# A change to a kernel

A Trainium2 kernel in raw Bass. Each change is traced through the code before it is run; then its result is given, and at the end why.

## The inputs

From the reference program:

~~~python
D_MODEL = 1024
BATCH = 1
SEQ = 256
DEPTH = 2
HEAD_DIM = 64
NSA_HEADS = 6
NSA_KV_GROUPS = 2
NSA_REP = NSA_HEADS // NSA_KV_GROUPS
N_BRANCH = 3
CMP_LEN = 32
CMP_STRIDE = 16
CMP_HIDDEN = 2 * HEAD_DIM
SEL_BLOCK = 64
SEL_TOP_N = 16
WINDOW = 512
NSA_Q_BLOCK = 32
MLA_HEADS = 5
MLA_Q_RANK = 256
MLA_KV_RANK = 128
MLA_NOPE_DIM = 64
MLA_ROPE_DIM = 32
MLA_V_DIM = 64
ATTN_Q_BLOCK = 128
RET_HEADS = 5
RET_CHUNK = 128
ROPE_THETA = 500000.0
PARTIAL_ROPE_DIM = HEAD_DIM // 4
RET_THETA = 10000.0
D_FF = 4 * D_MODEL
NORM_EPS = 1e-6
NEG_INF = -1e30
FORCE_SCORE = 1e9
NSA_Q_W = NSA_HEADS * HEAD_DIM
NSA_KV_W = NSA_KV_GROUPS * HEAD_DIM
NSA_GATE_W = NSA_HEADS * N_BRANCH
MLA_OUT_W = MLA_HEADS * MLA_V_DIM
RET_W = RET_HEADS * HEAD_DIM
MIX_WIDTH = NSA_Q_W + MLA_OUT_W + RET_W
IN_SIZES = (NSA_Q_W, NSA_KV_W, NSA_KV_W, NSA_KV_W, NSA_KV_W, NSA_KV_W, NSA_KV_W, NSA_GATE_W,
            MLA_Q_RANK, MLA_KV_RANK, MLA_ROPE_DIM, RET_W, RET_W, RET_W, RET_W)
CTX_LEN = 256
def setup_inputs(seed=0):
    out = dict(first_inputs(seed))
    for name, value in second_inputs(seed + 1).items():
        if name != "x":
            out[name + "_2"] = value
    return out
def setup_inputs(seed=0):
    import zlib
    import numpy as np
    out = dict(_drawn_inputs(seed))
    spreads = {}
    factors = {'ln1_gain': 2.784,
     'cmp_pos_k': 8.0,
     'mla_q_norm': 8.0,
     'mla_kv_norm': 8.0,
     'ret_gn_gain': 6.633,
     'final_gain': 2.807,
     'ctx_2': 3.464,
     'ab_b_ada_2': 8.0,
     'ab_norm_g_2': 8.0,
     'ab_conv_b_2': 8.0,
     'ab_ln_g_2': 8.0,
     'ab_ln_b_2': 8.0,
     'ab_q_norm_g_2': 8.0,
     'ab_k_norm_g_2': 8.0,
     'cd_b_ada_2': 8.0,
     'cd_norm_g_2': 7.008,
     'cd_rpb_2': 8.0}
    for name, (base, spread) in spreads.items():
        noise = np.random.default_rng([zlib.crc32(name.encode()), seed]).standard_normal(out[name].shape)
        drawn = base * np.exp(spread * noise) if base else spread * noise
        out[name] = __import__('jax').numpy.asarray(drawn.astype(out[name].dtype))
    for name, factor in factors.items():
        out[name] = (out[name] * factor).astype(out[name].dtype)
    return out
~~~

## The kernel

This version passes the check below. Parts that the changes do not touch are left out, as marked.

~~~python
from contextlib import ExitStack, contextmanager
import numpy as np
import concourse.bass as bass
from concourse import mybir
F32 = mybir.dt.float32
F32R = mybir.dt.float32r
I32 = mybir.dt.int32
ALU = mybir.AluOpType
ACT = mybir.ActivationFunctionType
AX = mybir.AxisListType
P = 128
D = 1024
KC = D // P
# ... lines 14 to 51 left out
D_HEADS, C_GROUPS = 8, 4
# ... lines 53 to 104 left out
def build_program(nc, dram, out):
    plan, first, first_part = slab_plan()
    with ExitStack() as ctx:
# ... lines 108 to 132 left out
        banks = ctx.enter_context(nc.psum_tensor("banks", [P, 8, BANK], F32))
# ... lines 134 to 306 left out
        def norm_programs(signals, hidden, tiles, scales, shifts=None, spare=None, load_rest=None, power=None, zeros=None,
                          behind=None):
            (squares_summed, norm_step, norm_rstd, scaled, scaled_too, x_turned, norm_high, norm_whole,
             norm_low) = signals
            T, per = len(tiles), len(scales)
            width = T * P
            span = width // per
            hi, lo = hidden
            mine = [n for n in range(T) if n % 2 == 0]
            others = [n for n in range(T) if n % 2 == 1]
# ... lines 317 to 381 left out
            def on_gpsimd(pool):
# ... lines 383 to 385 left out
                pool.wait_ge(squares_summed, T)
                here = rstd[:, ROW_RSTD:ROW_RSTD + T]
                step(nc.gpsimd.tensor_scalar(here, sums[:, 0:T], 1.0 / D, EPS, ALU.mult, ALU.add))
                last = nc.gpsimd.tensor_tensor(here, here, minus_half[:, 0:T], ALU.pow)
# ... lines 390 to 417 left out
            def on_tensor(pe):
                if load_rest is not None:
# ... lines 420 to 423 left out
                    for n, t in enumerate(tiles):
                        pe.wait_ge(x_tile_here[t], 16)
                        for c in range(KC):
                            mm = nc.tensor.transpose(turned(c)[:, n * P:(n + 1) * P], x[:, t, c * P:(c + 1) * P], ident[:])
                            if n == T - 1 and c == all_high(c) - 1:
# ... lines 429 to 503 left out
        def copy_out(engine, dst, src, scale=None, bias=None):
# ... lines 505 to 513 left out
        def ctx_rows(signals, c0=2, known=False):
            row_sums, row_rstd = sums[:, c0:c0 + 2], rstd[:, c0:c0 + 2]
            ctx_summed, ctx_step, ctx_rstd, ctx_scaled, ctx_scaled_too = signals
# ... lines 517 to 546 left out
        def ctx_chunks(signals, hidden, at, scale, shift, spare):
            ctx_turned, ctx_high, ctx_whole, ctx_low = signals
# ... lines 549 to 580 left out
        TURNED_SIGNALS = ("scores_ready", "max_ready", "probs_ready", "probs_scaled", "probs_turned", "turned_copied",
                          "values_ready", "dve_step", "y_ready", "high_ready")
        def turned_attention(signals, units, buffers, finish_vector, finish_scalar):
            probs, probsT, nmax, total, inverse = buffers
            n_units = len(units)
            HELD, TURNED = len(probs), len(probsT)
            S, T = 0, 4
            TURN, VALUES, SCALE = 3, 5, 2
            SUMS = 6
            (scores_ready, max_ready, probs_ready, probs_scaled, probs_turned, turned_copied,
             values_ready, dve_step, y_ready, high_ready) = signals
            def tensor_programs(pe):
                def scores(i):
# ... lines 594 to 597 left out
                    for r in range(n_rows):
                        for u in pair:
                            qT, kT, c0, n, _, _, _ = units[u]["rows"][r]
                            mm = nc.tensor.matmul(banks[:, S + u % 4, c0:c0 + n], qT, kT, start=True, stop=True)
                            if r == n_rows - 1:
                                mm.then_inc(scores_ready, 1)
                def turn(i):
# ... lines 605 to 607 left out
                    for c in range(units[i]["width"] // P):
                        mm = nc.tensor.transpose(banks[:, T + i % 2, c * P:(c + 1) * P],
                                                 probs[i % HELD][:, c * P:(c + 1) * P], ident[:])
                    mm.then_inc(probs_turned, 1)
                def values(i):
# ... lines 613 to 617 left out
                    for r in range(n_rows):
                        n_chunks = len(units[i]["rows"][r][4])
                        for c in range(n_chunks):
                            for u in pair:
                                _, _, c0, _, vs, _, out = units[u]["rows"][r]
                                mm = nc.tensor.matmul(out, vs[c], probsT[u % TURNED][:, c0 + c * P:c0 + (c + 1) * P],
# ... lines 624 to 642 left out
            def vector_programs(dve):
# ... lines 644 to 648 left out
                def find_max(i):
                    src = banks[:, S + i % 4, :]
# ... lines 651 to 654 left out
                def row_max(i, src, r):
                    _, _, c0, n, _, mask, _ = units[i]["rows"][r]
                    least = nmax[:, i % SUMS, r:r + 1]
# ... lines 658 to 660 left out
                    if m < n:
                        so_far = nmax[:, i % SUMS, r + 1:r + 2]
# ... lines 663 to 666 left out
                def invert(w):
                    dve.wait_ge(probs_ready, w + 1)
                    here = inverse[:, w % 3, 0:len(units[w]["rows"])]
                    return note(nc.vector.reciprocal(here, total[:, w % SUMS, 0:len(units[w]["rows"])]))
                def scale(w):
                    for r, (_, _, c0, n, _, _, _) in enumerate(units[w]["rows"]):
                        here = probs[w % HELD][:, c0:c0 + n]
                        last = nc.vector.tensor_scalar(here, here, inverse[:, w % 3, r:r + 1], None, ALU.mult)
# ... lines 675 to 693 left out
            def scalar_programs(act):
                def exponential(i):
# ... lines 696 to 700 left out
                    src = banks[:, S + i % 4, :]
                    for r, (_, _, c0, n, _, _, _) in enumerate(units[i]["rows"]):
                        last = nc.scalar.activation(probs[i % HELD][:, c0:c0 + n], src[:, c0:c0 + n], ACT.Exp,
                                                    scale=-1.0, bias=nmax[:, i % SUMS, r:r + 1],
                                                    accum_out=total[:, i % SUMS, r:r + 1])
                    last.then_inc(probs_ready, 1)
                def copy_turned(i):
# ... lines 708 to 711 left out
                    nc.scalar.copy(probsT[i % TURNED][:, 0:w], banks[:, T + i % 2, 0:w]).then_inc(turned_copied, 1)
# ... lines 713 to 725 left out
        def project_features(key, hidden, fgT, qT, kT, v_rows, silu_z, fourier_y, tables, spare, tanh_z, load_bias, mask_bias,
                             norm_of, ctx_norm, fourier, attention, n_units):
# ... lines 728 to 732 left out
            with stage("evacuated", "bias_here", "tables_here", "gates_here", "tanh_ready", "channels_ready",
# ... lines 734 to 738 left out
                    bias_masked, fourier_gated, fourier_high, *signals), nc.Block() as block:
                own_signals, signals = signals[0:len(TURNED_SIGNALS)], signals[len(TURNED_SIGNALS):]
                probs_ready = own_signals[TURNED_SIGNALS.index("probs_ready")]
                rows, chunks = ctx_rows(signals[0:5]), ctx_chunks(signals[5:9], hidden, SEQ, *ctx_norm, spare)
# ... lines 743 to 748 left out
                norm = norm_programs(signals[9:], hidden, *norm_of, spare=spare, behind=turn_first_gates)
# ... lines 750 to 776 left out
                tensor_programs, vector_programs, scalar_programs = attention(own_signals, fourier_vector, fourier_scalar)
# ... lines 778 to 803 left out
                def _(pe):
# ... lines 805 to 822 left out
                    begin_attention, attend = tensor_programs(pe)
# ... lines 824 to 855 left out
                    attend(turn_banks_free, beside)
                @block.scalar
                def _(act):
                    norm["scalar"](act)
                    def copy_products(s):
# ... lines 861 to 864 left out
                        if s == Q:
                            last = nc.scalar.activation(qT.rearrange("p (b f) s -> p b (f s)", b=2), at[:, 0:2, :],
                                                        ACT.Copy, scale=-HD ** -0.5)
                        if s == K:
                            for f in range(4):
                                last = nc.scalar.copy(kT[:, f, :], at[:, f, :])
# ... lines 871 to 893 left out
                    begin_attention, attend = scalar_programs(act)
# ... lines 895 to 903 left out
                    attend(copy_tokens)
                @block.vector
                def _(dve):
# ... lines 907 to 933 left out
                    begin_attention, attend = vector_programs(dve)
                    dve.wait_ge(bias_masked, TT * D_HEADS // 4)
                    begin_attention()
                    attend()
        def out_project(key, turned_y, tiles, gates=None, ctx_hidden=None, spare=None, attended=None, own_squares=None,
# ... lines 939 to 941 left out
            if attended is not None:
                gated_y, silu_z = attended
                gate_conv, high_conv, low_conv = last_conv
            y_hi, y_lo = turned_y
            ROWS_BANK = (4, 5, 2, 3)
            with stage("own_added", "own_squared", "own_step", "own_rstd", "gated", "tile_done", "turned_here", "gate_done", "high_ready",
                       "low_ready", "conv_gated", "conv_high", "conv_low", *CTX_ROW_SIGNALS, *CTX_SIGNALS) as (
                    own_added, own_squared, own_step, own_rstd, gated, tile_done, turned_here, gate_done, high_ready, low_ready,
                    conv_gated, conv_high, conv_low, *signals), nc.Block() as block:
                if beside:
                    rows = ctx_rows(signals[0:5], CTX_RSTD, True)
                    chunks = ctx_chunks(signals[5:9], ctx_hidden, 0, scales[:, 0, 1, :], ada[:, 0, 0:8, 1], spare)
# ... lines 954 to 961 left out
                def _(pe):
# ... lines 963 to 967 left out
                    def here(pe, q):
# ... lines 969 to 972 left out
                        elif q == 1:
                            pe.wait_ge(conv_low, 2)
# ... lines 975 to 993 left out
                def _(act):
# ... lines 995 to 997 left out
                        nc.scalar.copy(y_hi[:, 4 + g, :], gated_y[g]).then_inc(high_ready, 1)
                    if attended is None:
                        for g in range(4):
                            act.wait_ge(turned_here, g + 1)
                            nc.scalar.copy(y_hi[:, 2 * g:2 * g + 2, :], rows_turned(g)).then_inc(high_ready, 1)
# ... lines 1003 to 1010 stand in the diff
                            rows["scale_scalar"](act)
                        if beside and 2 <= q < 6:
                            for c in (2 * (q - 2), 2 * (q - 2) + 1):
                                chunks["high"](act, c)
                    split_ahead(split_hi, act, key)
# ... lines 1016 to 1037 left out
                def _(dve):
# ... lines 1039 to 1058 left out
                                                ALU.subtract).then_inc(low_ready, 1)
                    if attended is None:
                        for g in range(4):
                            dve.wait_ge(high_ready, g + 1)
                            nc.vector.tensor_tensor(y_lo[:, 2 * g:2 * g + 2, :], rows_turned(g),
                                                    y_hi[:, 2 * g:2 * g + 2, :].bitcast(F32),
# ... lines 1065 to 1076 stand in the diff
                            for g in range(4):
                                low(g)
                        if attended is not None and q == 3:
                            find_scales(1)
                        if beside and q == 1:
                            rows["scale_vector"](dve)
# ... lines 1083 to 1097 left out
                                                    ALU.mult).then_inc(gated, 1)
                            dve.wait_ge(gated, len(tiles) + i + 1)
                            src = mixed[:, t, cols]
                        nc.vector.tensor_tensor(x[:, t, cols], src, x[:, t, cols], ALU.add).then_inc(own_added, 1)
                    if own_squares is not None:
                        dve.wait_ge(own_rstd, 2)
# ... lines 1104 to 1113 stand in the diff
             turned_copied, values_ready, weighed, attend_step,
             aside_vector, aside_done) = signals
            def tensor_program(pe):
                def scores(i):
                    if i >= 3:
                        pe.wait_ge(probs_ready, i - 2)
                    pair = range(i, min(i + 2, n_units))
                    n_rows = len(units[i]["rows"])
# ... lines 1122 to 1128 stand in the diff
                    pe.wait_ge(probs_ready, i + 1)
                    if i >= 2:
                        pe.wait_ge(turned_copied, i - 1)
                    for c in range(units[i]["width"] // P):
                        mm = nc.tensor.transpose(banks[:, T + i % 2, c * P:(c + 1) * P],
                                                 probs[:, i % 3, c * P:(c + 1) * P], ident[:])
                    mm.then_inc(probs_turned, 1)
                def values(i):
                    pe.wait_ge(turned_copied, i + 1)
                    if i >= 2:
                        pe.wait_ge(weighed, i - 1)
                    for r, (_, _, c0, n, vs, _) in enumerate(units[i]["rows"]):
                        mm = accumulate(banks[:, O + i % 2, r * HD:(r + 1) * HD],
# ... lines 1142 to 1150 stand in the diff
                        turn(i - TURN)
                    if i >= VALUES:
                        values(i - VALUES)
                keep_busy(0, 4)
            def vector_program(dve):
                noted = [0]
                def note(instruction):
                    noted[0] += 1
                    instruction.then_inc(attend_step, 1)
                    return noted[0]
                def step_both(i, w):
# ... lines 1162 to 1168 stand in the diff
                        R = len(done["rows"])
                        here = inverse[:, w % 3, 0:R]
                        dve.wait_ge(probs_ready, w + 1)
                        inverted = note(nc.vector.reciprocal(here, total[:, w % SUMS, 0:R]))
                    if unit is not None:
                        last = row_max(i, unit, src, 0)
# ... lines 1175 to 1181 left out
                    if done is not None:
                        dve.wait_ge(attend_step, inverted)
                        dve.wait_ge(values_ready, w + 1)
                        for r in range(R):
                            last = done["weigh"](r, banks[:, O + w % 2, r * HD:(r + 1) * HD],
                                                 inverse[:, w % 3, r:r + 1])
                        last.then_inc(weighed, 1)
                def row_max(i, unit, src, r):
                    _, _, c0, n, _, mask = unit["rows"][r]
                    least = nmax[:, i % SUMS, r:r + 1]
# ... lines 1192 to 1194 left out
                    if m < n:
                        so_far = nmax[:, i % SUMS, r + 1:r + 2]
# ... lines 1197 to 1200 left out
                more = iter(()) if aside is None else aside(aside_vector, aside_done)
                for i in range(n_units + WEIGH):
                    step_both(i, i - WEIGH)
                    advance(more, 1)
                advance(more)
            def scalar_program(act):
                def exponential(i):
                    act.wait_ge(max_ready, i + 1)
                    if i >= 3:
# ... lines 1210 to 1216 stand in the diff
                                                    accum_out=total[:, i % SUMS, r:r + 1])
                    last.then_inc(probs_ready, 1)
                def copy_turned(i):
                    act.wait_ge(probs_turned, i + 1)
                    if i >= 2:
                        act.wait_ge(values_ready, i - 1)
                    w = units[i]["width"]
                    nc.scalar.copy(probsT[:, i % 2, 0:w], banks[:, T + i % 2, 0:w]).then_inc(turned_copied, 1)
                more = iter(()) if aside_scalar is None else aside_scalar(aside_vector, aside_done)
# ... lines 1226 to 1232 left out
        ATTEND_SIGNALS = ("scores_ready", "max_ready", "probs_ready", "inverted", "scaled_vector", "scaled_pool",
# ... lines 1234 to 1236 left out
        def attend_by_feature(signals, units, probs, probsT, finals, gate_chunk, aside, aside_scalar, next_key, burst,
                              first_here, rest_here, squares_here, banks_here):
            nmax, total, inverse = finals
            n_units = len(units)
            HELD, TURNED = len(probs), len(probsT)
            S, T = 0, 4
            SCALE, TURN, VALUES = 2, 3, 8
# ... lines 1244 to 1254 left out
            (scores_ready, max_ready, probs_ready, inverted, scaled_vector, scaled_pool,
             probs_turned, turned_copied, values_ready, gate_done, aside_vector, aside_done,
             variance_summed, variance_ready, roots_ready, spread_ready, roots_spread, rows_turned,
             groups_summed, kept) = signals
# ... lines 1259 to 1263 left out
            def tensor_program(pe):
                def scores(i):
# ... lines 1266 to 1268 left out
                    for r in range(n_rows):
                        for u in (i, i + 1):
                            qT, kT, c0, n, _, _ = units[u]["rows"][r]
                            mm = nc.tensor.matmul(banks[:, S + u % 4, c0:c0 + n], qT, kT, start=True, stop=True)
                            if r == n_rows - 1:
                                mm.then_inc(scores_ready, 1)
                def turn(i):
# ... lines 1276 to 1278 left out
                    for c in range(0, BANK, P):
                        mm = nc.tensor.transpose(banks[:, T + i % 2, c:c + P], probs[i % HELD][:, c:c + P], ident[:])
                    mm.then_inc(probs_turned, 1)
                def values(i):
# ... lines 1283 to 1286 left out
                    for r in range(len(units[i]["rows"])):
                        n_chunks = len(units[i]["rows"][r][4])
                        for c in range(n_chunks):
                            for u in pair:
                                _, _, c0, _, vs, out = units[u]["rows"][r]
                                mm = nc.tensor.matmul(out, vs[c], probsT[u % TURNED][:, c0 + c * P:c0 + (c + 1) * P],
# ... lines 1293 to 1314 left out
                for i in range(n_units + VALUES + 2):
                    if i % 2 == 1 and i + 1 < n_units:
# ... lines 1317 to 1319 left out
                        if i == 1:
                            squares_here(pe)
                            find_variance()
                            banks_here(pe)
# ... lines 1324 to 1339 left out
            def vector_program(dve):
# ... lines 1341 to 1355 left out
                def find_max(i):
                    src = banks[:, S + i % 4, :]
                    dve.wait_ge(scores_ready, i + 1)
                    for r, (_, _, c0, n, _, _) in enumerate(units[i]["rows"]):
                        last = nc.vector.tensor_reduce(nmax[:, i % SUMS, r:r + 1], src[:, c0:c0 + n], AX.X, ALU.min)
                    last.then_inc(max_ready, 1)
                def invert(w):
# ... lines 1363 to 1366 left out
                    nc.vector.reciprocal(inverse[:, w % SUMS, 0:n], total[:, w % SUMS, 0:n]).then_inc(inverted, 1)
                def scale(w):
                    dve.wait_ge(inverted, w + 1)
                    for r, (_, _, c0, n, _, _) in enumerate(units[w]["rows"]):
                        here = probs[w % HELD][:, c0:c0 + n]
                        last = nc.vector.tensor_scalar(here, here, inverse[:, w % SUMS, r:r + 1], None, ALU.mult)
                    last.then_inc(scaled_vector, 1)
                more = aside(aside_vector, aside_done, roots_spread)
# ... lines 1375 to 1394 left out
            def gpsimd_program(pool):
                pool.wait_ge(variance_ready, 1)
                nc.gpsimd.tensor_tensor(roots, roots, minus_half[:, 0:4], ALU.pow).then_inc(roots_ready, 1)
                for w in range(n_units):
                    if on_pool(w):
                        pool.wait_ge(inverted, w + 1)
                        for r, (_, _, c0, n, _, _) in enumerate(units[w]["rows"]):
                            here = probs[w % HELD][:, c0:c0 + n]
                            last = nc.gpsimd.tensor_tensor(
                                here, here, inverse[:, w % SUMS, r:r + 1].broadcast_to([P, n]), ALU.mult)
                        last.then_inc(scaled_pool, 1)
            def scalar_program(act):
                def exponential(i):
# ... lines 1408 to 1412 left out
                    src = banks[:, S + i % 4, :]
                    for r, (_, _, c0, n, _, _) in enumerate(units[i]["rows"]):
                        last = nc.scalar.activation(probs[i % HELD][:, c0:c0 + n], src[:, c0:c0 + n], ACT.Exp,
                                                    scale=-1.0, bias=nmax[:, i % SUMS, r:r + 1],
                                                    accum_out=total[:, i % SUMS, r:r + 1])
                    last.then_inc(probs_ready, 1)
                def copy_turned(i):
# ... lines 1420 to 1422 left out
                    nc.scalar.copy(probsT[i % TURNED], banks[:, T + i % 2, :]).then_inc(turned_copied, 1)
                more = aside_scalar(aside_vector, aside_done)
# ... lines 1425 to 1443 left out
        def rope_steps(dve, step, v, cos, sin, half, temps):
            T, H = v.shape[1], v.shape[2]
            shape = [P, T, H, half]
# ... lines 1447 to 1449 left out
            a, b, e, f = [t[:, 0:T * H * half].rearrange("p (t h d) -> p t h d", t=T, h=H) for t in temps]
# ... lines 1451 to 1459 left out
        def first_block(share_hidden):
            with ExitStack() as local:
# ... lines 1462 to 1469 left out
                nmax, total, inverse = (sb(n, [P, 6, 2]) for n in ("nmax", "total", "inverse"))
# ... lines 1471 to 1477 left out
                def mixers(layer, sb2, proj, qn, kvn, pos_of):
# ... lines 1479 to 1483 left out
                    probs, probsT = sb2("probs", [P, 3, 3 * P]), sb2("probsT", [P, 2, 3 * P])
# ... lines 1485 to 1512 left out
                    def next_low(*_):
# ... lines 1514 to 1516 left out
                                split_lo_piece(nc.vector, ("w_out", layer), q, i)
                                yield
                    def next_high(*_):
                        yield from (None,) * 5
                        for q in range(AHEAD):
# ... lines 1522 to 1529 stand in the diff
                    small_products(layer, turned_heads(proj, fT, k2, latents, qn, kvn), proj, latents, k2, flat, pos_of, kcT, vc, mla_q, mla_k, mla_v,
                                   cosT, sinT, four, gn_gain, head_mask, retain)
                pos_i = local.enter_context(nc.sbuf_tensor("pos_i", [P, TT], I32))
                pos = sb("pos", [P, TT])
                freqs = sb("freqs", [P, ROPE_N])
# ... lines 1535 to 1624 left out
        def scope(layer):
            with ExitStack() as local:
                yield lambda name, shape, dt=F32: local.enter_context(nc.sbuf_tensor(f"{name}_{layer}", shape, dt))
        def causal_unit(qT, kT, vs, causal, weigh, gates=None):
            return {"rows": [(qT[:, 0:P], kT[:, 0:P], 0, P, vs[0:1], causal[:, 0:P]),
                             (qT[:, P:2 * P], kT[:, 0:2 * P], P, 2 * P, vs, causal[:, P:3 * P])],
                    "width": 3 * P, "weigh": weigh, "gates": gates}
        def add_weigh(column):
            def weigh(t, product, inverse):
                here = mixed[:, t, column:column + HD]
                return nc.vector.scalar_tensor_tensor(out=here, in0=product, scalar=inverse, in1=here,
                                                      op0=ALU.mult, op1=ALU.add)
            return weigh
        def plain_weigh(column, tiles):
            def weigh(r, product, inverse):
                return nc.vector.tensor_scalar(mixed[:, tiles[r], column:column + HD], product, inverse, None, ALU.mult)
            return weigh
        def project_and_prepare(layer, hidden, widths, proj, four, cosT, sinT, gn_gain, branch, find_angles,
# ... lines 1643 to 1645 left out
            with stage("evacuated", "dve_step", "pool_step", "sums_ready", "rstd_ready", "tanh_ready", "gain_here",
                       "cond_tanh", "angles_ready", "angles_turned", "tile_done", *NORM_SIGNALS) as (
                    evacuated, dve_step, pool_step, sums_ready, rstd_ready, tanh_ready, gain_here, cond_tanh,
                    angles_ready, angles_turned, tile_done, *signals), nc.Block() as block:
                norm = norm_programs(signals, hidden, *norm_of, load_rest=load_rest, zeros=zeros)
# ... lines 1651 to 1703 left out
                def _(pool):
                    norm["gpsimd"](pool)
                    step = InOrder(pool, pool_step)
# ... lines 1707 to 1793 left out
        def small_products(layer, turning, proj, latents, k2, flat, pos_of, kcT, vc, mla_q, mla_k, mla_v, cosT, sinT, four, gn_gain,
# ... lines 1795 to 1806 left out
            with stage("latents_turned", "latents_here", "tokens_turned", "heads_turned", "heads_copied",
# ... lines 1808 to 1813 left out
                    cmp_values_ready, *signals), nc.Block() as block:
# ... lines 1815 to 1821 left out
                retain_sync, retain_tensor, retain_vector, retain_scalar, retain_gpsimd = retain(
                    signals, {"heads": heads_here, "keys": keys_here, "values": values_here})
# ... lines 1824 to 2001 left out
                    copy_heads(5)
                    keep_adapted(act, ("ada_small", layer), 0, 7, adapted(1)).then_inc(row_kept, 1)
                    retain_scalar(act)
                @block.gpsimd
                def _(pool):
                    retain_gpsimd(pool)
# ... lines 2008 to 2014 stand in the diff
            jobs = [(t, pair) for t in range(TT) for pair in range(3)]
            s, p = (four[:, i, 3 * P:3 * P + N * N_CMP].rearrange("p (j n) -> p j n", j=N) for i in range(2))
            pT = mixed[0:NG, 2, 0:NSA_G * P]
            s4 = s.rearrange("p (t a) n -> p t a n", t=TT)
            p4 = p.rearrange("p (t a) n -> p t a n", t=TT)
            by_group = four[:, 0, 3 * P:3 * P + N * N_CMP]
            SCORES, TURNED, VALUES = 7, 7, 3
# ... lines 2022 to 2033 left out
                return banks[:, 1 + t, 0:W]
            def by_head(a):
                return a.rearrange("p (h d) -> p h d", h=RET_H)
            def table(m):
                return m[:, :].rearrange("p (t n) -> p t n", t=TT)[:, :, 0:N_CMP].unsqueeze(2).broadcast_to(
# ... lines 2039 to 2049 stand in the diff
                    load_const(sp, x[:, TT:2 * TT, :], dram["ctx"])
            def tensor_program(pe):
                def scores_of(h):
                    qT, kT = heads[h]
                    nc.tensor.matmul(banks[:, 1 + h, 0:SEQ], kT[:, 0:P], qT[:, 0:SEQ], start=True, stop=True)
                    nc.tensor.matmul(banks[:, 1 + h, SEQ:SEQ + P], kT[:, P:SEQ], qT[:, P:SEQ],
# ... lines 2056 to 2063 left out
                def turn_heads(g):
                    if g >= 3:
                        pe.wait_ge(mla_copied, g - 2)
                    for j, src in enumerate(groups[g][0]):
                        mm = nc.tensor.transpose(banks[0:src.shape[-1], HEADS[g % 3], j * P:(j + 1) * P], src, ident[:])
                    mm.then_inc(mla_turned, 1)
# ... lines 2070 to 2073 left out
                for j, (t, pair) in enumerate(jobs):
                    mm = nc.tensor.matmul(banks[:, SCORES, j * NSA_G * N_CMP:(j + 4) * NSA_G * N_CMP],
# ... lines 2076 to 2088 left out
                pe.wait_ge(mix_kept, 1)
# ... lines 2090 to 2097 left out
                turn_conditions(adapted(2), banks[:, ADA_TURNED, 16:32]).then_inc(mix_turned, 1)
                for g in range(3, len(groups)):
                    turn_heads(g)
                attend_tensor(pe)
            def vector_program(dve):
# ... lines 2103 to 2108 left out
                step(nc.vector.tensor_tensor(s4, banks[:, SCORES, 0:N * N_CMP].rearrange(
# ... lines 2110 to 2126 left out
                nc.vector.tensor_copy(pT, banks[0:NG, TURNED, 0:NSA_G * P]).then_inc(cmp_probs_copied, 1)
                for t in range(TT):
                    dve.wait_ge(squared, t + 1)
                    nc.vector.tensor_reduce(kept_sums[:, t * RET_H:(t + 1) * RET_H], by_head(sq[:, t, :]), AX.X,
                                            ALU.add).then_inc(sums_ready, 1)
                dve.wait_ge(cmp_values, 1)
# ... lines 2133 to 2142 stand in the diff
                    last = nc.vector.tensor_tensor(
                        by_head(o[:, t, :]), by_head(retained(t)),
                        rstd[:, t * RET_H:(t + 1) * RET_H].unsqueeze(2).broadcast_to([P, RET_H, HD]), ALU.mult)
                step(last)
                nc.vector.tensor_tensor(o, o, proj[:, 0:TT, RG0:RG0 + W], ALU.mult).then_inc(retained_ready, 1)
                dve.wait_ge(mix_turned, 1)
                add_biases(0, 3 * layer + 1, banks[:, ADA_TURNED, 0:32], 2)
                attend_vector(dve)
            def scalar_program(act):
                act.wait_ge(shifted, 1)
                nc.scalar.activation(p, s, ACT.Exp).then_inc(exp_ready, 1)
                keep_adapted(act, ada_key, 0, ADA, adapted(2)).then_inc(mix_kept, 1)
# ... lines 2155 to 2157 left out
                for g, (_, copies) in enumerate(groups):
                    act.wait_ge(mla_turned, g + 1)
                    for copy in copies:
                        last = copy(nc.scalar, banks[:, HEADS[g % 3], :])
                    last.then_inc(mla_copied, 1)
                attend_scalar(act)
            def gpsimd_program(pool):
                step = InOrder(pool, pool_step)
# ... lines 2166 to 2170 left out
        def feed_forward(layer, sb2, hidden, norm_of, ctx_hidden):
# ... lines 2172 to 2185 left out
            with stage("relu_ready", "square_ready", "high_ready", "u_ready", "tile_done", "weights_here", "weights_half",
# ... lines 2187 to 2190 left out
                    gained_squared, two_step, product_ready, two_rstd, kept, gates_out, *signals), nc.Block() as block:
                rows = ctx_rows(signals[0:5], CTX_RSTD)
                norm = norm_programs(signals[5:], hidden, *norm_of, power=-1)
# ... lines 2194 to 2410 left out
        def project_and_norm(key, turned_y, tiles, gate, gain, squares, last_chunk, last_fourier):
# ... lines 2412 to 2414 left out
            with stage("gain_here", "gated", "added", "tile_done", "squared", "pool_step", "rstd_ready", "gained",
                       "left_normed", "right_normed", "y_gated", "y_high", "y_low", "fourier_gated", "fourier_high",
                       "fourier_low") as (
                    gain_here, gated, added, tile_done, squared, pool_step, rstd_ready, gained,
# ... lines 2419 to 2460 left out
                def _(pool):
                    step = InOrder(pool, pool_step)
# ... lines 2463 to 2508 left out
        def second_block(shared_hidden, free_shared):
            with ExitStack() as local:
# ... lines 2511 to 2518 left out
                with scope("ab") as sb2:
# ... lines 2520 to 2528 left out
                    conv_y = mixed[:, :, 0:BANK]
# ... lines 2530 to 2561 left out
                    tanh_y = proj[:, :, BANK:2 * BANK]
                    def finish_conv(vector_step, scalar_step, roots_spread):
                        dve = nc.vector
                        dve.wait_ge(roots_spread, 1)
                        for c in range(4):
                            dve.tensor_tensor(conv_y[:, c, :], conv_y[:, c, :], rstd_rows,
# ... lines 2568 to 2574 stand in the diff
                            yield
                            dve.wait_ge(vector_step, n + 1)
# ... lines 2577 to 2585 stand in the diff
                                take_low(c - 1)
                                yield
                    def gate_conv(c):
                        return nc.vector.scalar_tensor_tensor(out=conv_y[:, c, :], in0=conv_y[:, c, :], scalar=0.25,
                                                              in1=silu_z[c], op0=ALU.mult, op1=ALU.mult)
                    def take_high(c):
                        return nc.scalar.copy(y_hi[:, c, :], conv_y[:, c, :])
                    def take_low(c):
                        return nc.vector.tensor_tensor(y_lo[:, c, :], conv_y[:, c, :], y_hi[:, c, :].bitcast(F32),
                                                       ALU.subtract)
                    def finish_conv_scalar(vector_step, scalar_step):
                        yield
                        for c in range(4):
                            nc.scalar.wait_ge(vector_step, c + 1)
                            nc.scalar.activation(tanh_y[:, c, :], conv_y[:, c, :], ACT.Tanh,
                                                 scale=ln_cols[:, 8 + c:9 + c],
# ... lines 2602 to 2608 stand in the diff
                    def attention(signals, rooms, *here):
                        return attend_by_feature(signals, units, [proj[:, t, 0:BANK] for t in range(4)],
                                                 [mixed[:, t, BANK:2 * BANK] for t in range(4)] + rooms, sums2,
                                                 gate_chunk, finish_conv, finish_conv_scalar, "ab_out",
                                                 ("cd_turn", turn_row, "cd_heads", head_rows), *here)
                    project_and_convolve("ab_in", hidden, proj, uT, conv_w, conv_b, head_gains, axial, gained, gain_cols,
                                         ln_cols, silu_z, conv_y, head_groups, head_rows,
                                         ((0, 1), [sc[0][0]], [sh[0][0]]), attention)
                    out_project("ab_out", turned_y, (0, 1, 2, 3), [gate_rows[:, v, :] for v in range(2)],
                                attended=(gated_y, silu_z[4:8]), last_conv=(gate_conv, take_high, take_low),
# ... lines 2619 to 2621 left out
                with scope("cd") as sb2:
                    y_fourier = mixed[:, 3, :].rearrange("p (f s) -> p f s", s=SEQ)
                    qT, silu_z = sb2("qT", [P, D_HEADS // 2, SEQ]), sb2("silu_z", [P, KC, SEQ])
                    kT, v_rows = sb2("kT", [P, D_HEADS // 2, 2 * SEQ]), sb2("v_rows", [P, 4, BANK])
# ... lines 2626 to 2653 left out
                    for k in range(D_HEADS // 2):
                        for t in own:
                            for h in (2 * k, 2 * k + 1):
                                lanes = slice(h % 2 * HD, (h % 2 + 1) * HD)
                                vs = [v_rows[:, t2, h * HD:(h + 1) * HD] for t2 in range(4)]
                                units.append({"rows": [(qT[lanes, k, t * P:(t + 1) * P], kT[lanes, k, :], 0, BANK, vs,
# ... lines 2660 to 2696 left out
                    with scope("cd") as sb3:
# ... lines 2698 to 2702 left out
                        probs = [x[:, t, half * BANK:(half + 1) * BANK] for t in (2, 3) for half in range(2)]
                        probsT = [fgT[:, 2 * i:2 * i + 2, :].rearrange("p g s -> p (g s)") for i in range(2)] + [
                            spare[:].rearrange("p a s -> p (a s)"), sb3("probsT", [P, BANK])[:]]
                        def attention(signals, vector_too, scalar_too):
                            def both_vector(dve, i, values_ready, y_ready, high_ready):
                                finish_vector(dve, i, values_ready, y_ready, high_ready)
                                vector_too(dve, i)
                            def both_scalar(act, i, y_ready, high_ready):
                                finish_scalar(act, i, y_ready, high_ready)
                                scalar_too(act, i)
                            return turned_attention(signals, units, (probs, probsT) + sums2, both_vector, both_scalar)
                        project_features("cd_in", hidden, fgT, qT, kT, v_rows, silu_z, y_fourier, tables, spare, tanh_z,
                                         load_bias, mask_bias, (own, [sc[1][0]], [sh[1][0]]), (sc[1][1], sh[1][1]),
                                         (gate_fourier, high_fourier, low_fourier), attention, len(units))
# ... lines 2717 to 2743 left out
        def project_and_convolve(key, hidden, proj, uT, conv_w, conv_b, head_gains, axial, gained, gain_cols,
                                 ln_cols, silu_z, conv_y, head_groups, head_rows, norm_of, attention):
# ... lines 2746 to 2754 left out
            H = B_HEADS + B_KV
            HEADS_A_PART = 8
            squares_in_order = [t * H + h for heads in (range(B_HEADS), range(B_HEADS, H)) for t in range(4) for h in heads]
            with stage("evacuated", "tanh_ready", "glu_ready", "zeroed", "tap_done", "weights_here", "weights_half",
                       "tables_here", "sums_ready", "pool_step", "z_tanh", "z_ready", "mean_ready", "ln_here", "centred",
# ... lines 2760 to 2763 left out
                    tables_here, sums_ready, pool_step, z_tanh, z_ready, mean_ready, ln_here, centred, squared,
                    chunk_done, taps_summed, head_roots_ready, own_scaled, context_scaled, heads_step, heads_rotated,
                    heads_turned, heads_copied, heads_copied_too, row_kept, squares_added, *signals), \
# ... lines 2767 to 2769 left out
                own_signals, signals = signals[0:len(ATTEND_SIGNALS)], signals[len(ATTEND_SIGNALS):]
                norm = norm_programs(signals, hidden, *norm_of, spare=spare)
# ... lines 2772 to 2780 left out
                attend_sync, attend_tensor, attend_vector, attend_gpsimd, attend_scalar = attention(
# ... lines 2782 to 2802 left out
                def _(pool):
                    norm["gpsimd"](pool)
                    zero_pads(uT, zeroed)
                    step = InOrder(pool, pool_step)
# ... lines 2807 to 2870 left out
                def _(pe):
# ... lines 2872 to 2882 left out
                    attend_tensor(pe)
                @block.scalar
                def _(act):
# ... lines 2886 to 2938 left out
                    for half in range(2):
                        c = slice(2 * half, 2 * half + 2)
                        nc.scalar.activation(mixed[:, c, BANK:2 * BANK], conv_y[:, c, :],
# ... lines 2942 to 2949 left out
                    attend_scalar(act)
                @block.vector
                def _(dve):
# ... lines 2953 to 3004 left out
                    nc.vector.scalar_tensor_tensor(out=conv_y[:, :, SEQ:2 * SEQ], in0=ctx, scalar=2.0 / BANK,
                                                   in1=ada_rows[:, 2 * D:3 * D].rearrange("p (c s) -> p c s", c=4),
                                                   op0=ALU.mult, op1=ALU.add).then_inc(centred, 1)
                    nc.vector.scalar_tensor_tensor(out=conv_y[:, :, 0:SEQ], in0=own, scalar=2.0 / BANK,
                                                   in1=conv_y[:, :, 0:SEQ], op0=ALU.mult, op1=ALU.add).then_inc(centred, 1)
# ... lines 3010 to 3019 left out
                    attend_vector(dve)
# ... lines 3021 to 3124 left out
def _layout(a):
# ... lines 3126 to 3131 left out
    d["positions"] = np.ascontiguousarray(np.asarray(a["positions"]).reshape(TT, P).T)
# ... lines 3133 to 3176 left out
~~~

## The check

Each version is built for the chip and then run in the instruction-level simulator with its race detector on. The run must end, and the outputs must be finite and agree with the reference within bounds. A version can fail by a data race, a semaphore race, a deadlock, NaN or inf, wrong values, a read of memory that it has not written, or a refusal by the build. The simulator fills memory that was never written with NaN and refuses most reads of bytes that still belong to an earlier tile.

## Change 1, to the kernel above

~~~diff
--- before.py
+++ after.py
@@ -1003,8 +1003,9 @@
                     for q in range(8):
                         split_own(split_hi, act, key, q)
                         if attended is not None and q == 1:
-                            act.wait_ge(conv_gated, 1)
-                            high_conv(3).then_inc(conv_high, 1)
+                            for c in (2, 3):
+                                act.wait_ge(conv_gated, c - 1)
+                                high_conv(c).then_inc(conv_high, 1)
                             for g in range(4):
                                 high(g)
                         if beside and q == 1:
@@ -1065,12 +1066,13 @@
                                                     ALU.subtract).then_inc(low_ready, 1)
                     for q in range(8):
                         if attended is not None and q == 0:
-                            gate_conv(3).then_inc(conv_gated, 1)
+                            for c in (2, 3):
+                                gate_conv(c).then_inc(conv_gated, 1)
                             gate(1)
                             gate(3)
-                            low_conv(2).then_inc(conv_low, 1)
-                            dve.wait_ge(conv_high, 1)
-                            low_conv(3).then_inc(conv_low, 1)
+                            for c in (2, 3):
+                                dve.wait_ge(conv_high, c - 1)
+                                low_conv(c).then_inc(conv_low, 1)
                         split_own(split_lo, dve, key, q)
                         if attended is not None and q == 1:
                             split_lo(dve, key, 1)
@@ -1104,10 +1106,11 @@
                         nc.vector.tensor_scalar(mixed[:, 1, :], x[:, 1, :], own_root[:, 1:2], None, ALU.mult)
         FIRST_ATTEND_SIGNALS = ("scores_ready", "max_ready", "probs_ready", "probs_turned", "turned_copied",
                                 "values_ready", "weighed", "attend_step", "aside_vector", "aside_done")
-        def attend(signals, units, buffers, aside, aside_scalar, banks_here):
+        def attend(signals, units, buffers, aside, aside_scalar, first_banks_here,
+                   other_banks_here):
             probs, probsT, nmax, total, inverse = buffers
             n_units = len(units)
-            S, T, O = 0, 4, 6
+            SCORES, T, O = (0, 3, 1, 2), 4, 6
             TURN, VALUES, WEIGH = 2, 4, 5
             SUMS = 6
             (scores_ready, max_ready, probs_ready, probs_turned,
@@ -1122,7 +1125,7 @@
                     for r in range(n_rows):
                         for u in pair:
                             qT, kT, c0, n, _, _ = units[u]["rows"][r]
-                            mm = nc.tensor.matmul(banks[:, S + u % 4, c0:c0 + n], qT, kT, start=True, stop=True)
+                            mm = nc.tensor.matmul(banks[:, SCORES[u % 4], c0:c0 + n], qT, kT, start=True, stop=True)
                             if r == n_rows - 1:
                                 mm.then_inc(scores_ready, 1)
                 def turn(i):
@@ -1142,9 +1145,11 @@
                                         [(probsT[:, i % 2, c0 + c * P:c0 + (c + 1) * P], v)
                                          for c, v in enumerate(vs)])
                     mm.then_inc(values_ready, 1)
-                banks_here(pe)
+                first_banks_here(pe)
                 scores(0)
                 for i in range(n_units + VALUES):
+                    if i == 1:
+                        other_banks_here(pe)
                     if i % 2 == 1 and i + 1 < n_units:
                         scores(i + 1)
                     if TURN <= i < n_units + TURN:
@@ -1162,7 +1167,7 @@
                     unit = units[i] if i < n_units else None
                     done = units[w] if w >= 0 else None
                     gates = None if done is None else done.get("gates")
-                    src = banks[:, S + i % 4, :]
+                    src = banks[:, SCORES[i % 4], :]
                     if unit is not None:
                         dve.wait_ge(scores_ready, i + 1)
                     if done is not None:
@@ -1210,7 +1215,7 @@
                         act.wait_ge(probs_turned, i - 2)
                     if i >= SUMS:
                         act.wait_ge(weighed, i - SUMS + 1)
-                    src = banks[:, S + i % 4, :]
+                    src = banks[:, SCORES[i % 4], :]
                     for r, (_, _, c0, n, _, _) in enumerate(units[i]["rows"]):
                         last = nc.scalar.activation(probs[:, i % 3, c0:c0 + n], src[:, c0:c0 + n], ACT.Exp,
                                                     scale=-1.0, bias=nmax[:, i % SUMS, r:r + 1],
@@ -1522,8 +1527,8 @@
                             for i in range(PIECES):
                                 split_hi_piece(nc.scalar, ("w_out", layer), q, i)
                                 yield
-                    def attention(signals, banks_here):
-                        return attend(signals, units, (probs, probsT, nmax, total, inverse), next_low, next_high, banks_here)
+                    def attention(signals, *banks_here):
+                        return attend(signals, units, (probs, probsT, nmax, total, inverse), next_low, next_high, *banks_here)
                     def retain(signals, here):
                         return compress_and_retain(signals, layer, proj, fT, kcT, vc, cmp_add, cmp_keep, branch, decay, four,
                                                    groups, here, attention)
@@ -2008,7 +2013,7 @@
         RETAIN_SIGNALS = ("cmp_scores", "retain_step", "shifted", "exp_ready", "cmp_probs_ready", "cmp_probs_turned",
                           "cmp_probs_copied", "cmp_values", "ret_scores", "faded_ready", "ret_values", "squared",
                           "sums_ready", "rstd_ready", "pool_step", "mix_kept", "mix_turned", "mla_turned",
-                          "mla_copied", "retained_ready", *FIRST_ATTEND_SIGNALS)
+                          "mla_copied", "values_gated", "retained_ready", *FIRST_ATTEND_SIGNALS)
         def compress_and_retain(signals, layer, proj, fT, kcT, vc, cmp_add, cmp_keep, branch, decay, four, groups, here,
                                 attention):
             N, NG = NSA_H * TT, NSA_H * N_CMP
@@ -2039,11 +2044,13 @@
                     [P, TT, NSA_H, N_CMP])
             (cmp_scores, retain_step, shifted, exp_ready, cmp_probs_ready, cmp_probs_turned, cmp_probs_copied,
              cmp_values, ret_scores, faded_ready, ret_values, squared, sums_ready, rstd_ready,
-             pool_step, mix_kept, mix_turned, mla_turned, mla_copied, retained_ready, *signals) = signals
-            def banks_here(pe):
+             pool_step, mix_kept, mix_turned, mla_turned, mla_copied, values_gated, retained_ready, *signals) = signals
+            def first_banks_here(pe):
                 pe.wait_ge(mla_copied, 4)
+                pe.wait_ge(values_gated, 1)
+            def other_banks_here(pe):
                 pe.wait_ge(retained_ready, 1)
-            attend_tensor, attend_vector, attend_scalar = attention(signals, banks_here)
+            attend_tensor, attend_vector, attend_scalar = attention(signals, first_banks_here, other_banks_here)
             def sync_program(sp):
                 load_behind(sp, ada_key, 1)
                 if layer == 0:
@@ -2133,10 +2140,11 @@
                 gates = branch[:, 0, :].rearrange("p (t h b) -> p t h b", t=TT, h=NSA_H)[:, :, :, 0]
                 for g in range(NSA_G):
                     here = slice(g * 3, (g + 1) * 3)
-                    nc.vector.tensor_tensor(
+                    last = nc.vector.tensor_tensor(
                         mixed[:, 0:TT, g * 3 * HD:(g + 1) * 3 * HD].rearrange("p t (h d) -> p t h d", h=3),
                         banks[:, VALUES + g, 0:NSA_H * HD].rearrange("p (t h d) -> p t h d", t=TT, h=3),
                         gates[:, :, here].unsqueeze(3).broadcast_to([P, TT, 3, HD]), ALU.mult)
+                last.then_inc(values_gated, 1)
                 dve.wait_ge(rstd_ready, 1)
                 o = mixed[:, 0:TT, D - W:D]
                 for t in range(TT):
@@ -2568,7 +2576,7 @@
                                               ALU.mult).then_inc(vector_step, 1)
                             yield
                         for c in range(4):
-                            y, n = conv_y[:, c, :], 4 + 3 * c
+                            y, n = conv_y[:, c, :], (4, 7, 10, 12)[c]
                             dve.wait_ge(scalar_step, c + 1)
                             dve.tensor_scalar(y, y, ln_cols[:, c:c + 1], ln_cols[:, 4 + c:5 + c], ALU.mult,
                                               ALU.add).then_inc(vector_step, 1)
@@ -2577,9 +2585,11 @@
                             dve.scalar_tensor_tensor(out=y, in0=tanh_y[:, c, :], scalar=1.0, in1=y, op0=ALU.add,
                                                      op1=ALU.mult).then_inc(vector_step, 1)
                             yield
-                            if c < 3:
+                            if c < 2:
                                 dve.wait_ge(vector_step, n + 2)
                                 gate_conv(c).then_inc(vector_step, 1)
+                                yield
+                            else:
                                 yield
                             if c in (1, 2):
                                 dve.wait_ge(scalar_step, 4 + c)
@@ -2602,7 +2612,7 @@
                                                  bias=ln_cols[:, 12 + c:13 + c]).then_inc(scalar_step, 1)
                             yield
                         yield from (None,) * 3
-                        for c in range(3):
+                        for c in range(2):
                             nc.scalar.wait_ge(vector_step, 4 + 3 * (c + 1))
                             take_high(c).then_inc(scalar_step, 1)
                             yield from (None,) * 4
~~~

### Trace

1. Hunks in order, without judgement.
 - `out_project`, scalar: `high_conv(2)` joins `high_conv(3)`; semaphores `conv_gated`, `conv_high`.
 - `out_project`, vector: `gate_conv(2)` is added, and `low_conv(2)` now waits on `conv_high`.
 - `attend`: two bank callbacks replace one. `S + u % 4` becomes `SCORES[u % 4]` with (0, 3, 1, 2), in the matmul, `step_both` and `exponential`. `other_banks_here(pe)` runs at `i == 1`.
 - `attention` in `first_block`: passes `*banks_here`.
 - `RETAIN_SIGNALS`: new `values_gated`, set on the last gating multiply.
 - `finish_conv` and `finish_conv_scalar`: gate and high cover two chunks instead of three; the table of `n` is (4, 7, 10, 12).

2. `conv_gated` and `conv_high` counts. The vector engine issues `gate_conv(2)` (`conv_gated` 1) and `gate_conv(3)` (2). Scalar waits `c - 1`: 1 before `high_conv(2)`, 2 before `high_conv(3)`. It then raises `conv_high` to 1 and 2. Vector waits 1 before `low_conv(2)` and 2 before `low_conv(3)`. Each wait has one increment source, in one queue's order. `low_conv(2)` also reads `conv_y` written by `gate_conv(2)` on its own engine. The Trainium skill's VectorE page warns that the pipeline drain does not make such a read safe without a semaphore; here the path gate, `conv_gated`, high, `conv_high`, low supplies one.

3. Can this cross-wait lock? Vector stops at `conv_high` 1 before its `split_own(..., 0)`. Scalar must pass `split_own(split_hi, act, key, 0)` to reach `q == 1`. The old code had the same stop, with vector waiting for `conv_high` 1 from scalar's `q == 1`. `gate(1)` and `gate(3)` are still issued ahead of that stop, and `high(g)` still follows the conv part on scalar. No new edge points backwards.

4. Does TensorE read chunk 2 of `y_hi` too early, now that it is written in this block? The printed wait is `pe.wait_ge(conv_low, 2)` at `q == 1`. Before the change `conv_low` 1 belonged to chunk 2 and 2 to chunk 3, so that wait already had to guard the low part of chunk 2. It now also covers the high part, since low follows high. The product loop itself is left out; a read of high chunk 2 ahead of that wait is not visible.

5. Are the operands of `gate_conv(2)` still intact in the later block? `conv_y[:, 2, :]` is `mixed[:, 2, 0:512]`. `out_project` later uses `mixed[:, t, cols]` as the destination of its gated product, on vector, after these instructions. That product needs TensorE results that wait for `conv_low` 2, so scalar's read in `high_conv(2)` has finished. `silu_z[2]` has no printed writer in this block; chunk 3 sits in the same list.

6. `vector_step` by hand. The multiplies give 1 to 4.
 - c=0, n=4: affine 5, wait 5, combine 6, wait 6, gate 7.
 - c=1, n=7: affine 8, combine 9, gate 10.
 - c=2, n=10: affine 11, wait 11, combine 12, no gate.
 - c=3, n=12: affine 13, wait 13, combine 14.

 The table (4, 7, 10, 12) agrees. Scalar's high waits are `4 + 3 * (c + 1)`: 7 and 10, exactly the two gates.

7. `scalar_step`: four tanh steps give 4, high 0 gives 5, high 1 gives 6. Vector's `wait_ge(scalar_step, 4 + c)` for c=1 asks 5 before `take_low(0)`, and for c=2 asks 6 before `take_low(1)`. Both are reached. The removed third high was counted only by nothing printed here. The `else: yield` keeps the c=2 pace equal to before; c=3 gains one yield at the end with no work behind it.

8. Names and arity in the attention change. `RETAIN_SIGNALS` inserts `values_gated` between `mla_copied` and `retained_ready`; the unpacking inserts it in the same place. `attend` takes seven arguments and receives five plus two. Printed uses of `S` in `attend` are all three replaced. The tuple named `SCORES` is local to `attend`, and `SCORES = 7` stays local to `compress_and_retain`.

9. Which old contents do the first scores meet? Units 0 and 1 go to banks 0 and 3; units 2 and 3 to banks 1 and 2. Bank 3 was `VALUES + 0`, read by the vector gating at g=0; bank 4 by g=1. `values_gated` rises on the g=1 instruction only. Is g=0 complete by then? The PSUM page gives VectorE a strict FIFO queue, and the VectorE page says an op does not start until the pipe of the one before is empty, except for instructions not held. Both are in one queue and read the same quadrants, with PSUM input and output quadrants unchanged; the g=0 reads lie ahead in the stream. That closes bank 3. It matters because the PSUM page makes overlap on one bank and quadrant an error.

10. Bank 0: `pe.wait_ge(mla_copied, 4)` is kept in `first_banks_here`, so every group it covered is still covered ahead of both score pairs. The value of `HEADS` is left out. The set of score banks is still 0 to 3, and every use formerly excluded by that wait remains excluded.

11. Banks 1 and 2 hold `retained(t)`, read by vector until `retained_ready`. In the loop, i=0 issues no scores, and `turn` starts at 2. At i=1, `other_banks_here(pe)` waits `retained_ready` 1 before `scores(2)` writes banks 1 and 2. The order of the two lines is right.

12. Could vector's `add_biases` read of `ADA_TURNED` now overlap early scores? It comes after `retained_ready` on vector, so the old wait did not order it against banks 0 to 3 either; a bank there would have raced already. Banks 4 and up are touched only after `probs_ready`, which needs vector to be inside `attend_vector`. The order holds.

13. Reuse: `scores(4)` waits `probs_ready` 2, so units 0 and 1 are exponentiated before banks 0 and 3 are rewritten; `scores(6)` waits 4 for banks 1 and 2. The map is one-to-one modulo 4, and vector and scalar index it the same way. `keep_busy(0, 4)` runs after the last values.

14. Deadlock by `values_gated`? Vector reaches the gating after `cmp_values` and earlier products, all queued on TensorE ahead of `attend_tensor`; `mix_turned` is too. `rstd_ready` comes from GpSimd. No vector wait before `retained_ready` needs the scores.

15. Weighing: counts agree, and every moved bank has a wait. The riskiest new access is the write of bank 3 by `scores(0)`, closed by `pe.wait_ge(values_gated, 1)`; second is TensorE's read of `y_hi` chunk 2, closed by `conv_low` 2 with its loop unseen. The forecast is that the version passes.

Verdict before the run: it passes the check (chance of passing: 86 in 100).

### Result

The version passed the check.

## Why change 1 passed

A near version deadlocked:

~~~text
DeadlockException: Deadlock detected!
simulate(): machine quiescent with 8 timeline(s) still parked — deadlock:
  Core 0: DVE waits for an instruction of its own.
  Core 0: DVE is stuck at I-10232 (TensorScalarPtr, kernel.py:2585): aside_vector_9 (Sem192) is 13 and must be >= 14. DVE I-10232 (TensorScalarPtr, kernel.py:2585) would add 1, but DVE is stuck at it.
  Core 0: SP is stuck at I-10274 (EventSemaphore, just before kernel.py:163): barrier_Pool_Activation_PE_DVE_SP_release (Sem97) is 0 and must be >= 1. PL I-10277 (EventSemaphore, just before kernel.py:297) would add 4, but comes 5 instructions after I-8234, where PL is stuck; 4 more instructions would add to it.
[cut]
~~~

From that version to this one:

~~~diff
--- before.py
+++ after.py
@@ -2577,5 +2577,5 @@
                             yield
                         for c in range(4):
-                            y, n = conv_y[:, c, :], 4 + 3 * c
+                            y, n = conv_y[:, c, :], (4, 7, 10, 12)[c]
                             dve.wait_ge(scalar_step, c + 1)
                             dve.tensor_scalar(y, y, ln_cols[:, c:c + 1], ln_cols[:, 4 + c:5 + c], ALU.mult,
~~~

The most breakable place is the hand-kept count on `vector_step` in `finish_conv`. Each chunk waits for `n + 1`, its own affine step. With the gate now under `if c < 2:`, chunks 0 and 1 add three steps each and chunks 2 and 3 add two. After the four multiplies, the counts on entry are 4, 7, 10 and 12, which is what `(4, 7, 10, 12)[c]` holds. For c = 3 the affine brings the count to 13 and the wait asks 13.

The near version kept `4 + 3 * c`, which gives n = 13 for c = 3. Its wait asked 14 while only 13 increments came ahead of it. The message says so: `aside_vector_9` "is 13 and must be >= 14", and the only adder named is the DVE instruction that is itself stuck, which by its line number, 2585, is the combine after the affine. The parked SP barrier waits on Pool, which is stuck too, at I-8234.

In the kernel before the change, `if c < 3` let chunk 2 gate as well. That third gate supplied step 13, so `4 + 3 * c` was right there. On scalar, `range(2)` waits for 7 and 10, exactly the two gates that remain.

The deciding rule comes from the code: a wait is met only if enough increments are issued without needing that wait. The message confirms the missing one.

The trace in hindsight. The forecast was right. Step 6 decided it: it ran all four chunks, found entry counts 4, 7, 10, 12 and a wait of 13 for the last chunk, which the near version's "is 13 and must be >= 14" confirms from the other side. Step 7's 5 and 6 on `scalar_step` recount correctly.

Steps 4, 5, 10 and 14 rested partly on left-out lines: the product loop, the writer of `silu_z[2]`, the value of `HEADS`, and the unprinted vector waits and products. The pass settles those doubts for the simulator only; the chip was not run.

To carry over. When a conditional increment is taken out of a loop whose waits use a closed formula of the loop index, recount the semaphore for every trip, above all the trips after the first one that lost its increment.
